# A change to a kernel

A Trainium2 kernel in raw Bass. Each change is traced through the code before it is run; then its result is given, and at the end why.

## The inputs

From the reference program:

~~~python
D_MODEL = 1024
BATCH = 1
SEQ = 256
DEPTH = 1
DEC_BATCH = 8
DEC_SEQ = 8
PAST_LEN = 2048
PAGE_SIZE = 128
MIX_WIDTH = D_MODEL
POOL_WIDTH = MIX_WIDTH // 2
GMLP_WIDTH = MIX_WIDTH - POOL_WIDTH
POOL_WINDOWS = (2, 4, 8, 16)
N_POOL_GROUPS = len(POOL_WINDOWS)
POOL_GROUP = POOL_WIDTH // N_POOL_GROUPS
POOL_HIST = max(POOL_WINDOWS) - 1
CHUNK = 128
N_GMLP_HEADS = 4
GMLP_HEAD = GMLP_WIDTH // N_GMLP_HEADS
IN_WIDTH = POOL_WIDTH + 2 * GMLP_WIDTH
N_EXPERT_GROUPS = 4
EXPERTS_PER_GROUP = 8
N_EXPERTS = N_EXPERT_GROUPS * EXPERTS_PER_GROUP
TOP_K_INNER = 2
D_EXPERT = D_MODEL // 2
PLE_DIM = 256
EPS = 1e-6
kernel_name = 'hybrid_pool_gmlp_hmoe_decode_step'
_drawn_inputs = setup_inputs
def setup_inputs(seed: int = 0) -> dict:
    key = jax.random.key(seed)
    ks = jax.random.split(key, 32)
    f = jnp.float32
    nrm = lambda k, shape, s: jax.random.normal(k, shape, f) * s
    gain = lambda k, shape: 1.0 + 0.05 * jax.random.normal(k, shape, f)
    return {
        'x_prompt': nrm(ks[0], (BATCH, SEQ, D_MODEL), 1.0),
        'x_sample': nrm(ks[1], (DEC_BATCH, DEC_SEQ, D_MODEL), 1.0),
        'state_pool': nrm(ks[2], (DEPTH, DEC_BATCH, POOL_HIST, POOL_WIDTH), 0.5),
        'p_prompt': nrm(ks[3], (DEPTH, BATCH, SEQ, PLE_DIM), 1.0),
        'p_sample': nrm(ks[4], (DEPTH, DEC_BATCH, DEC_SEQ, PLE_DIM), 1.0),
        'g_mix': gain(ks[5], (DEPTH, D_MODEL)),
        'w_in': nrm(ks[6], (DEPTH, D_MODEL, IN_WIDTH), D_MODEL ** -0.5),
        'w_pool': nrm(ks[7], (DEPTH, N_POOL_GROUPS, POOL_GROUP, POOL_GROUP), POOL_GROUP ** -0.5),
        'pool_scale': gain(ks[8], (DEPTH, POOL_WIDTH)),
        'g_v': gain(ks[9], (DEPTH, GMLP_WIDTH)),
        'b_v': nrm(ks[10], (DEPTH, GMLP_WIDTH), 0.02),
        'w_spatial': nrm(ks[11], (DEPTH, N_GMLP_HEADS, CHUNK, CHUNK), CHUNK ** -0.5),
        'b_spatial': gain(ks[12], (DEPTH, N_GMLP_HEADS, CHUNK)),
        'w_out': nrm(ks[13], (DEPTH, MIX_WIDTH, D_MODEL), MIX_WIDTH ** -0.5),
        'g_ffn': gain(ks[14], (DEPTH, D_MODEL)),
        'w_rg': nrm(ks[15], (DEPTH, D_MODEL, N_EXPERT_GROUPS), D_MODEL ** -0.5),
        'b_rg': nrm(ks[16], (DEPTH, N_EXPERT_GROUPS), 0.01),
        'w_re': nrm(ks[17], (DEPTH, D_MODEL, N_EXPERTS), D_MODEL ** -0.5),
        'b_re': nrm(ks[18], (DEPTH, N_EXPERTS), 0.01),
        'w_eg': nrm(ks[19], (DEPTH, N_EXPERTS, D_MODEL, D_EXPERT), D_MODEL ** -0.5),
        'w_eu': nrm(ks[20], (DEPTH, N_EXPERTS, D_MODEL, D_EXPERT), D_MODEL ** -0.5),
        'w_ed': nrm(ks[21], (DEPTH, N_EXPERTS, D_EXPERT, D_MODEL), D_EXPERT ** -0.5),
        'w_ple': nrm(ks[22], (DEPTH, PLE_DIM, D_MODEL), PLE_DIM ** -0.5),
        'g_ple': gain(ks[23], (DEPTH, D_MODEL)),
        'w_ple_gate': nrm(ks[24], (DEPTH, D_MODEL, D_MODEL), D_MODEL ** -0.5),
        'g_final': gain(ks[25], (D_MODEL,)),
    }
def setup_inputs(seed=0):
    import zlib
    import numpy as np
    out = dict(_drawn_inputs(seed))
    spreads = {}
    factors = {'b_v': 2.726, 'b_rg': 4.766, 'b_re': 5.126, 'g_ple': 7.73}
    for name, (base, spread) in spreads.items():
        noise = np.random.default_rng([zlib.crc32(name.encode()), seed]).standard_normal(out[name].shape)
        drawn = base * np.exp(spread * noise) if base else spread * noise
        out[name] = __import__('jax').numpy.asarray(drawn.astype(out[name].dtype))
    for name, factor in factors.items():
        out[name] = (out[name] * factor).astype(out[name].dtype)
    return out
~~~

## The kernel

This version passes the check below. Parts that the changes do not touch are left out, as marked.

~~~python
from contextlib import ExitStack
import numpy as np
import concourse.bass as bass
from concourse import mybir
from concourse.alu_op_type import AluOpType as ALU
ACT = mybir.ActivationFunctionType
AX = mybir.AxisListType
F32 = mybir.dt.float32
F32R = mybir.dt.float32r
BF16 = mybir.dt.bfloat16
I32 = mybir.dt.int32
U32 = mybir.dt.uint32
P = 128
D = 1024
KC = D // P
SEQ, DEC_B, DEC_L = 256, 8, 8
NS = DEC_B * DEC_L
NT = SEQ + NS
TILES = 3
ROWS = [P, P, NS]
W = 512
NG = 4
# ... lines 23 to 26 left out
NE = 32
# ... lines 28 to 30 left out
SLOTS = 48
# ... lines 32 to 45 left out
def need(eng, sem, value):
    if not (isinstance(value, int) and value <= 0):
        eng.wait_ge(sem, value)
def chain(eng, sem):
    count = [0]
    def link(ins):
        count[0] += 1
        ins.then_inc(sem, 1)
        eng.wait_ge(sem, count[0])
    return link
def build(nc, x_prompt, x_sample, state_pool, p_prompt, p_sample, g_mix, w_in, w_pool, pool_scale,
# ... lines 57 to 60 left out
    with ctx:
        ctx.enter_context(nc.allow_non_contiguous_dma(reason="small transposed weights"))
        def sem(name):
            return ctx.enter_context(nc.semaphore(name))
# ... lines 65 to 85 left out
        place = sb("place", [P, TILES, NE])
        tok = sb("tok", [P, TILES, 3], BF16)
        e_row = sb("e_row", [P, NE])
        row_in = sb("row_in", [SLOTS, NE + 2], I32)
        row_out = sb("row_out", [SLOTS, NE + 2], I32)
# ... lines 91 to 93 left out
        with ExitStack() as mixer:
            def sa(name, shape, dt=F32):
                return sb(name, shape, dt, mixer)
            perm = sa("perm", [P, TILES, KC, P])
            nT = sa("nT", [P, KC, TILES * P])
            mixT = sa("mixT", [P, KC, NT])
            vt = sa("vt", [P, TILES, W])
            g_row = sa("g_row", [P, D])
# ... lines 102 to 111 stand in the diff
            xr = sb("xr", [P, KC, 2, 2, HALF], F32R, experts)
            xz = sb("xz", [P, 2, 2, P], F32, experts)
            h32 = sb("h32", [P, 4, P], F32, experts)
            hr = sb("hr", [P, 4, 2, HALF], F32R, experts)
# ... lines 116 to 119 left out
        p_tok = mixT[:, 0:3, 0:PLE]
# ... lines 121 to 126 left out
        bd_raw, bd = (small_w[0:NS, a:a + NG * NS].rearrange("p (h t) -> p h t", h=NG)
                      for a in (3 * W, 3 * W + NG * NS))
# ... lines 129 to 131 left out
        bst = cols[:, 84:84 + 6 * TILES].rearrange("p (t s) -> p t s", t=TILES)
        mv = cols[:, 84 + 6 * TILES:84 + 8 * TILES].rearrange("p (t s) -> p t s", t=TILES)
# ... lines 134 to 140 stand in the diff
        junk = win[:, :, :, :].rearrange("p a g n -> p (a g n)")[:, 0:TILES * D].rearrange(
            "p (t d) -> p t d", t=TILES)
        zp = ext[:, :, HIST:EXT_S]
        zs = ext[:, :, EXT_S:EXT].rearrange("p g (b n) -> p g b n", b=DEC_B)
# ... lines 145 to 158 stand in the diff
            a = taken[0]
            taken[0] += n
            assert taken[0] <= NG * EXT
# ... lines 162 to 165 left out
        em, oh1, oh2, tmp = take_t(NE), take_t(NE), take_t(NE), take_t(NE)
# ... lines 167 to 171 left out
        before, ones_b = low_ones[:, 0, :], low_ones[:, 1, :]
# ... lines 173 to 179 stand in the diff
        setup_in, wpl_in = sem("setup_in"), sem("w_pool_in")
# ... lines 181 to 185 left out
        vec_c, pass_c = sem("vector_chain"), sem("pass_chain")
        sq, ms, rt_s = sem("squares_summed"), sem("mean_squares"), sem("roots")
        normed, nT_s, nT_f = sem("rows_normed"), sem("normed_transposed"), sem("transposes_copied")
# ... lines 189 to 192 left out
        v_ms, v_rt, v_n, v_out = sem("v_variance"), sem("v_root"), sem("v_normed"), sem("v_stored")
# ... lines 194 to 199 stand in the diff
        ex_in, ex2_in = sem("group_shifted"), sem("second_shifted")
        iota_s, sel_r, idx_s, rows_r, most_r = (sem(n) for n in (
            "slot_numbers", "selection_ready", "slots_picked", "slot_rows_ready", "most_ready"))
        pads = sem("pads_zeroed")
        turns = sem("pool_turns")
# ... lines 205 to 213 left out
        gate_in, gl_in = sem("gate_in"), sem("last_gains_in")
        h2_s, sq2, ms2, rt2, nrm2 = (sem(n) for n in (
            "moe_added", "squares2", "mean_squares2", "roots2", "rows_gained"))
        tr2, cp2, gt_s, sig_s, h3_s, y_s, out_s = (sem(n) for n in (
            "transposed2", "copied2", "gate_done", "sigmoid_done", "h_final", "y_ready", "y_stored"))
        block = ctx.enter_context(nc.Block())
        def over_pass(eng, one_pass):
            one_pass(0)
            eng.wait_ge(most_r, 1)
            busiest = eng.value_load(most[0:1, 0:1], min_val=0, max_val=NT)
# ... lines 224 to 244 left out
        def _(sp):
# ... lines 246 to 281 left out
            def store_mixer():
# ... lines 283 to 289 left out
                sp.dma_start(new_vchunk[0].rearrange("b l w -> (b l) w"), vt[0:NS, 2, :]).then_inc(v_out, 16)
            def store_hn():
                for t, r in enumerate(ROWS):
                    sp.wait_ge(normed, 3 + t + 1)
                    sp.dma_start(hn_rows[t * P:t * P + r, :],
                                 perm[0:r, t].rearrange("p k q -> p (k q)")).then_inc(hn_out, 16)
            def first_round(n, i, q, first, last):
                for slot, tenant, count, kind, e in ((0, a_s, NG, 0, 0), (1, v_s, TILES, 1, 0),
                                                     (5, pl_s, NG, 2, 0), (3, wo_s, TILES, 0, 1),
                                                     (4, wo_s, TILES, 1, 1)):
                    sp.wait_ge(tenant, count)
# ... lines 301 to 312 left out
            for s in range(2):
                sp.wait_ge(unit_done, UNITS * (PAIRS - 1) + 2 * (3 + s) + 2)
                sp.dma_start(ring[:, 3 + s, :], w_gate_v[:, 4 * D * s:4 * D * (s + 1)]).then_inc(gate_in, 16)
# ... lines 316 to 319 left out
            sp.wait_ge(y_scat, 16 * NE)
            for t, r in enumerate(ROWS):
                for c in range(2):
                    sp.dma_start(ring[0:r, c, t * D:(t + 1) * D],
                                 moe_rows[c * NT + t * P:c * NT + t * P + r, :]).then_inc(moe_in[t], 16)
# ... lines 325 to 332 left out
        def _(pool):
# ... lines 334 to 347 left out
            link(nc.gpsimd.iota(e_row[:, :], [[1, NE]], base=0, channel_multiplier=0,
# ... lines 349 to 353 left out
            nc.gpsimd.memset(ones, 1.0).then_inc(const_s, 1)
# ... lines 355 to 361 stand in the diff
            nc.gpsimd.affine_select(out=wsT[:, :, :], in_=wsT[:, :, :], compare_op=ALU.is_ge, fill=0.0,
# ... lines 363 to 371 left out
            link(nc.gpsimd.tensor_copy(tok[:, :, 0:2], tok_f))
            nc.gpsimd.affine_select(out=before, in_=ones_b, compare_op=ALU.is_gt, fill=0.0, base=0,
                                    pattern=[[1, P]], channel_multiplier=-1).then_inc(const_s, 1)
            def slot_numbers():
                nc.gpsimd.iota(sel_s, [[1, SLOTS], [0, NE]], base=0, channel_multiplier=0,
                               allow_small_or_imprecise_dtypes=True).then_inc(iota_s, 1)
            def gather(x, i):
                need(pool, x_done, x)
                pool.sem_inc(turns, 1)
# ... lines 381 to 383 left out
                pool.sem_inc(turns, 1)
                for e in range(2):
                    nc.gpsimd.indirect_dma_start(
                        xg[e * SLOTS:(e + 1) * SLOTS, :], None, hn_rows,
                        bass.IndirectOffsetOnAxis(cur[:, e:e + 1].bitcast(U32), 0),
                        bounds_check=NT - 1, oob_is_err=False).then_inc(x_gath, 16)
            def scatter(x, i):
                need(pool, y_scat, x * 16)
                pool.sem_inc(turns, 1)
# ... lines 393 to 395 left out
                pool.sem_inc(turns, 1)
                nc.gpsimd.indirect_dma_start(
# ... lines 398 to 403 stand in the diff
                    for e in range(2):
# ... lines 405 to 410 left out
            def one_pass(q):
                if isinstance(q, int):
                    pool.wait_ge(normed, 6)
                slot_numbers()
                if isinstance(q, int):
                    pool.wait_ge(lg_s, 1)
                    zero(xr[:, :, :, :, SLOTS:HALF].bitcast(F32), xz[:, :, :, SLOTS:P],
                         h32[:, :, SLOTS:P], hr[:, :, :, SLOTS:HALF].bitcast(F32))
# ... lines 419 to 426 stand in the diff
                nc.gpsimd.memset(spare[:, 0:1], 0.0).then_inc(pass_done, 1)
                pool.wait_ge(pass_done, q + 1)
                pool.sem_inc(turns, 1)
# ... lines 430 to 432 left out
        def _(pe):
            mm = nc.tensor.matmul
            def tr(out, in_):
                k = in_.shape[0]
                return nc.tensor.transpose(out, in_, ident[0:k, 0:k])
            pe.wait_ge(ident_s, 1)
            def transposes(t, r, bank, m):
                for k in range(KC):
                    last = tr(ps[:, bank + k // 4, (k % 4) * P:(k % 4) * P + m], perm[0:m, t, k, :])
                return last
            for t, r in enumerate(ROWS):
# ... lines 444 to 446 left out
                transposes(t, r, 4 + 2 * (t % 2), r).then_inc(nT_s, 1)
            w_a, w_v, w_u = (ring[:, s, :].rearrange("p (k n) -> p k n", k=KC) for s in range(3))
            pe.wait_ge(nT_f, 3)
            pe.wait_ge(raw_in[0], 16)
            for g in range(NG):
                for k in range(KC):
                    last = mm(ps[:, 4 + g, 0:NT], w_a[:, k, g * P:(g + 1) * P], nT[:, k, 0:NT],
# ... lines 454 to 472 left out
            for t, r in enumerate(ROWS):
                for k in range(KC):
                    last = mm(ps[0:r, t, :], nT[:, k, t * P:t * P + r], w_v[:, k, :],
                              start=k == 0, stop=k == KC - 1)
# ... lines 477 to 479 left out
            for g in range(NG):
                if g:
                    pe.wait_ge(a_f, g)
                for k in range(KC):
                    last = mm(ps[:, 3 + g, 0:NT], w_u[:, k, g * P:(g + 1) * P], nT[:, k, 0:NT],
                              start=k == 0, stop=k == KC - 1)
# ... lines 486 to 489 left out
            for g in range(NG):
                last = tr(ps[0:NS, 0, g * NS:(g + 1) * NS], bd_raw[:, g, :])
            last.then_inc(set_s, 1)
            for g in range(NG):
                tr(ps[0:HIST, 7, g * P:(g + 1) * P], ext[:, g, EXT_S - HIST:EXT_S])
            for g in range(NG):
                last = tr(ps[0:NS, 2, g * P:(g + 1) * P], a_new[:, g, :])
            last.then_inc(hst_s, 1)
            pe.wait_ge(wsp_f, 2)
            pe.wait_ge(v_n, 3)
# ... lines 500 to 505 stand in the diff
                    out = ps[:, g // 2, (g % 2) * SEQ + c * P:(g % 2) * SEQ + (c + 1) * P]
                    mm(out, vt[:, c, g * P:(g + 1) * P], wsT[:, g, :], start=True, stop=False)
                    mm(out, ones, bsp[:, g, :], start=False, stop=True)
                out = ps[:, 3, g * NS:(g + 1) * NS]
                mm(out, vt[0:NS, 2, g * P:(g + 1) * P], bd[:, g, :], start=True, stop=False)
                last = mm(out, ones, bss[:, g * NS:(g + 1) * NS], start=False, stop=True)
# ... lines 512 to 516 left out
            for g in range(NG):
                mm(ps[:, 4 + g, 0:NT], wpl[:, g, :], mixT[:, g, :], start=True, stop=True).then_inc(pl_s, 1)
# ... lines 519 to 523 left out
            def w_out_product(t, r):
                for half in range(2):
                    for k in range(KC):
                        w = ring[:, 3 + k // 4, (k % 4) * D + half * BLOCK:(k % 4) * D + (half + 1) * BLOCK]
                        last = mm(ps[0:r, 2 * t + half, :], mixT[:, k, t * P:t * P + r], w,
                                  start=k == 0, stop=k == KC - 1)
# ... lines 530 to 555 stand in the diff
                    pe.wait_ge(ple_in, 16)
                    pe.wait_ge(nT_f, 6)
                need(pe, ple_f, n - 1 if n > 3 else 0)
                for k in range(2):
                    done = mm(ps[0:ROWS[t], ple_bank[n], :], pT[:, k, t * P:t * P + ROWS[t]],
# ... lines 561 to 567 stand in the diff
                for c in range(t + 1):
                    mm(ps[:, PLACES, t * NE:(t + 1) * NE], before if c == t else ones_b, memb[:, c, :],
                       start=c == 0, stop=c == t)
            for c in range(TILES):
# ... lines 572 to 589 stand in the diff
                    last = tr(p_x[:, k // 4, (k % 4) * P:(k % 4) * P + 2 * SLOTS],
                              xg[:, k * P:(k + 1) * P])
                last.then_inc(x_done, 1)
            def multiply(n, u, first, last):
                pe.wait_ge(lo_ready, n * UNITS + u + 1)
                slot, e, down = u // 2, u // 6, u % 6 >= 4
                for b in range(UBLOCKS):
# ... lines 597 to 606 left out
                    if b < SBLOCKS:
                        mm(out, parts, hi[:, u % HI_RING, cut], start=begin, stop=False)
                        done = mm(out, parts, lo[:, u % LO_RING, cut], start=False, stop=end)
                    else:
                        done = mm(out, z, ring[:, slot, blk * BLOCK:(blk + 1) * BLOCK],
                                  start=begin, stop=end)
                done.then_inc(unit_done, counted(u, first, last))
            def turn_hidden(x):
                if isinstance(x, int) and x == 0:
                    pe.wait_ge(ple_f, 6)
                pe.wait_ge(gu_copied, 2 * x + 2)
                need(pe, hr_ready, x)
                for c in range(2):
                    for j in range(4):
                        done = mm(p_t[:, c, j, :], gu[:, c, j, :], fold[:, :], start=True, stop=True)
                done.then_inc(t_done, 1)
            def step(n, i, q, first, last):
# ... lines 624 to 626 left out
                for u in range(UNITS):
                    if not has(u, first, last):
# ... lines 629 to 632 left out
                    if u == 10:
                        turn_x(n + 1)
                        pe.wait_ge(hr_ready, x + 1)
                        need(pe, y_added, x)
# ... lines 637 to 667 stand in the diff
            def norm(t, r, col, s_sq, s_ms, s_rt, base):
# ... lines 669 to 673 left out
            for t, r in enumerate(ROWS):
                act.wait_ge(x_in[t], 16)
# ... lines 676 to 683 stand in the diff
            act.dma_start(rt[:, :, NG:NG + NE], w_re[0].rearrange("(p k) n -> p k n", k=KC)).then_inc(small_in, 16)
# ... lines 685 to 687 left out
            for t, r in enumerate(ROWS):
# ... lines 689 to 692 left out
            for g in range(NG):
# ... lines 694 to 696 left out
                acti(mixT[:, NG + g, :], ps[:, 3 + g, 0:NT], ACT.Gelu_apprx_tanh).then_inc(u_f, 1)
            act.wait_ge(set_s, 2)
            acti(bd, ps[0:NS, 0, 0:NG * NS].rearrange("p (h t) -> p h t", h=NG), ACT.Copy).then_inc(wsp_f, 1)
            act.wait_ge(small_in, 48)
            for g in range(NG):
                act.wait_ge(pl_s, g + 1)
                acti(mixT[:, g, :], ps[:, 4 + g, 0:NT], ACT.Copy, scale=psc[:, g:g + 1]).then_inc(pl_f, 1)
            for t, r in enumerate(ROWS):
# ... lines 705 to 710 left out
            def copy_ple(n):
                t, half = n // 2, n % 2
                act.wait_ge(ple_s, n + 1)
                acti(ple[0:ROWS[t], t, half * BLOCK:(half + 1) * BLOCK], ps[0:ROWS[t], ple_bank[n], :],
                     ACT.Copy).then_inc(ple_f, 1)
# ... lines 716 to 727 left out
            def high_w(n, i, q, u, first, last):
# ... lines 729 to 734 left out
                acti(hi[:, u % HI_RING, :], ring[:, u // 2, off:off + SPLIT],
                     ACT.Copy).then_inc(hi_ready, counted(u, first, last))
            def copy_gu(n, x, u):
                c = (u % 6) // 2
                act.wait_ge(unit_done, n * UNITS + u + 1)
                if c == 0:
                    need(act, t_done, x)
                acti(gu[:, c, :, :].rearrange("p j q -> p q j"),
                     p_gu[:, c, :].rearrange("p (q j) -> p q j", j=4), ACT.Copy).then_inc(gu_copied, 1)
            def silu(x):
                act.wait_ge(t_done, x + 1)
                need(act, hr_ready, x)
                acti(sg[:, :, :], p_t[:, 0], ACT.Silu).then_inc(silu_done, 1)
            def step(n, i, q, first, last):
                x = (q * PAIRS + i) * 2
                def high(*units):
                    for u in units:
                        high_w(n, i, q, u, first, last)
                if not first:
                    copy_gu(n - 1, x - 1, 9)
# ... lines 755 to 769 stand in the diff
                    high_x(n)
                    high(0, 1, 2)
                if not first:
                    copy_y(x - 2, (n - 1) * UNITS + 12)
                if not last:
                    high(3)
                if not first:
                    silu(x - 1)
                    high(4, 5)
                if not last:
                    copy_gu(n, x, 1)
                    high(6, 7)
                    copy_gu(n, x, 3)
                    high(8, 9)
                if not first:
                    copy_y(x - 1, n * UNITS + 6)
                if not last:
                    high(10)
                    silu(x)
                    high(11)
# ... lines 790 to 793 left out
            for t, r in enumerate(ROWS):
                act.wait_ge(h2_s, 2 * t + 2)
                norm(t, r, 0, sq2, ms2, rt2, 0)
            for t, r in enumerate(ROWS):
                act.wait_ge(scale2, t + 1)
                sig = (mixT[0:r, :, :].rearrange("p a b -> p (a b)") if t != 1 else win_flat[0:r, :])[:, 0:D]
                for half in range(2):
                    act.wait_ge(gt_s, 2 * t + half + 1)
# ... lines 802 to 810 left out
        def _(dve):
            V = nc.vector
            link = chain(dve, vec_c)
            def mean_square(t, r, col, s_sq, s_ms, base):
                dve.wait_ge(s_sq, base + t + 1)
                V.tensor_scalar(stat[0:r, col + 1, t:t + 1], stat[0:r, col, t:t + 1], 1.0 / D, EPS,
                                ALU.mult, ALU.add).then_inc(s_ms, 1)
            def norm_rows(t, r, col, s_sq, s_ms, s_rt, base, gain, out, done):
# ... lines 819 to 822 left out
                if out is None:
                    out = perm[0:r, t].rearrange("p k q -> p q k")
                    src = src.rearrange("p (q k) -> p q k", k=KC)
                    g = g.rearrange("p (q k) -> p q k", k=KC)
                V.scalar_tensor_tensor(out=out, in0=src, scalar=stat[0:r, col + 3, t:t + 1], in1=g,
                                       op0=ALU.mult, op1=ALU.mult).then_inc(done, 1)
            def copy_turned(t, m, bank):
                V.tensor_copy(nT[:, :, t * P:t * P + m],
# ... lines 831 to 837 stand in the diff
                norm_rows(t, r, 0, sq, ms, rt_s, 0, g_row, None, normed)
            for t, r in enumerate(ROWS):
                dve.wait_ge(nT_s, t + 1)
                copy_turned(t, r, 4 + 2 * (t % 2))
# ... lines 842 to 846 left out
            for g in range(NG):
                dve.wait_ge(a_s, g + 1)
                V.tensor_copy(zp[:, g, :], ps[:, 4 + g, 0:SEQ])
                V.tensor_copy(a_new[:, g, :], ps[:, 4 + g, SEQ:NT])
                V.tensor_copy(zs[:, g, :, HIST:EXT_B],
                              ps[:, 4 + g, SEQ:NT].rearrange("p (b l) -> p b l", b=DEC_B)).then_inc(a_f, 1)
            dve.wait_ge(pT_s, 1)
            for k in range(2):
                for t, r in enumerate(ROWS):
# ... lines 856 to 882 left out
            for t, r in enumerate(ROWS):
# ... lines 884 to 886 left out
                V.tensor_scalar(stat[0:r, 5, t:t + 1], mv[0:r, t, 1:2], EPS, None, ALU.add).then_inc(v_ms, 1)
# ... lines 888 to 890 left out
            for t, r in enumerate(ROWS):
# ... lines 892 to 894 left out
                V.tensor_tensor(vt[0:r, t, :], vt[0:r, t, :], bv_row[0:r], ALU.add).then_inc(v_n, 1)
            dve.wait_ge(hst_s, 1)
            V.tensor_copy(hp_out, ps[0:HIST, 7, :]).then_inc(hst_f, 1)
            V.tensor_copy(hs_out, ps[0:NS, 2, :]).then_inc(hst_f, 1)
# ... lines 899 to 901 left out
            V.tensor_tensor(mixT[:, NG:KC, 0:SEQ], mixT[:, NG:KC, 0:SEQ],
                            ps[:, 0:2, :].rearrange("p b (g s) -> p (b g) s", g=2), ALU.mult).then_inc(sp_f, 1)
            V.tensor_tensor(mixT[:, NG:KC, SEQ:NT], mixT[:, NG:KC, SEQ:NT],
                            ps[:, 3, 0:NG * NS].rearrange("p (g s) -> p g s", g=NG), ALU.mult).then_inc(sp_f, 1)
            dve.wait_ge(hst_out, 32)
            dve.wait_ge(g_row_in, 32)
            for t, r in enumerate(ROWS):
                dve.wait_ge(wo_s, t + 1)
                V.tensor_tensor(h[0:r, t, :].rearrange("p (b n) -> p b n", b=2),
                                h[0:r, t, :].rearrange("p (b n) -> p b n", b=2),
                                ps[0:r, 2 * t:2 * t + 2, :], ALU.add).then_inc(h_s, 1)
                if t:
# ... lines 914 to 921 stand in the diff
                return a.rearrange("p t (g e) -> p t g e", g=NG)
            numbers = e_row[:, :].unsqueeze(1).to_broadcast([P, TILES, NE])
# ... lines 924 to 930 stand in the diff
                last = V.max(out=top[:, t, :], in_=grp[:, t, :])
# ... lines 932 to 938 left out
            link(V.tensor_scalar(pen, pen, -1.0, BIG, ALU.add, ALU.mult))
            for t in range(TILES):
                last = V.tensor_tensor(groups(em)[:, t], groups(le)[:, t],
                                       pen[:, t, :].unsqueeze(2).to_broadcast([P, NG, NE // NG]), ALU.add)
# ... lines 943 to 951 left out
            V.tensor_tensor(oh1, numbers, bc(top_n[:, :, 0:1], NE), ALU.is_equal)
            link(V.tensor_tensor(oh2, numbers, bc(top_n[:, :, 1:2], NE), ALU.is_equal))
            link(V.tensor_tensor(memb, oh1, oh2, ALU.add))
            V.memset(memb[NS:P, 2, :], 0.0).then_inc(memb_s, 1)
            dve.wait_ge(memb_s, 1)
            link(V.tensor_scalar(tmp, memb, -NOWHERE, NOWHERE, ALU.mult, ALU.add))
            link(V.tensor_copy(tok[:, :, 2:3], top_n[:, :, 1:2]))
            dve.wait_ge(pos_s, 1)
            link(V.tensor_tensor(place[:, :, :], tmp,
                                 ps[:, PLACES, 0:TILES * NE].rearrange("p (t e) -> p t e", t=TILES), ALU.add))
            def choose(e_end):
                for t in range(TILES):
                    last = V.tensor_tensor(
                        sel[:, t, :, 0:e_end], sel_s[:, :, 0:e_end],
                        place_b[:, t, 0:e_end].unsqueeze(1).to_broadcast([P, SLOTS, e_end]), ALU.is_equal)
                last.then_inc(sel_r, 1)
            def first_slots(q, step):
                dve.wait_ge(iota_s, q + 1)
                step(V.tensor_copy(place_b, place[:, :, :]))
                choose(2)
                dve.wait_ge(idx_s, 2 * q + 1)
# ... lines 973 to 979 stand in the diff
                out = ps[0:SLOTS, IDX, 0:3 * NE].rearrange("p (e c) -> p e c", c=3)
                step(V.tensor_scalar(r_a, out[:, :, 0], float(EMPTY), None, ALU.add))
                step(V.tensor_tensor(r_a, r_a, out[:, :, 1], ALU.add))
                step(V.tensor_tensor(r_b, out[:, :, 2], e_row[0:SLOTS, :], ALU.is_equal))
                V.tensor_copy(row_in[:, 0:NE], r_a)
                V.scalar_tensor_tensor(out=row_out[:, 0:NE], in0=r_b, scalar=float(NT), in1=r_a,
                                       op0=ALU.mult, op1=ALU.add).then_inc(rows_r, 1)
            first_slots(0, link)
            link(V.tensor_reduce(m_1[:, 0, :], ps[:, PLACES, TILES * NE:(TILES + 1) * NE], AX.X, ALU.max))
# ... lines 989 to 991 left out
            link(V.tensor_reduce(s_g, grp_w, AX.X, ALU.add))
            dve.wait_ge(e2_s, 1)
            link(V.tensor_scalar(m_1, e_2, 1.0, None, ALU.add))
# ... lines 995 to 997 left out
            def low_x(x):
                dve.wait_ge(xhi_done, x + 1)
                src = p_x.rearrange("p b (k s) -> p (b k) s", s=P)
                for e in range(2):
# ... lines 1002 to 1004 left out
                    last = V.tensor_copy(xz[:, :, e, 0:SLOTS], src[:, UBLOCKS - 1:KC:UBLOCKS, cut])
                last.then_inc(xr_ready, 1)
            def add_y(x):
                dve.wait_ge(y_copied, x + 1)
# ... lines 1009 to 1014 stand in the diff
                off = (u % 2) * UBLOCKS * BLOCK
                V.tensor_tensor(lo[:, u % LO_RING, :], ring[:, u // 2, off:off + SPLIT],
                                hi[:, u % HI_RING, :].bitcast(F32),
                                ALU.subtract).then_inc(lo_ready, counted(u, first, last))
            def hidden(x, units):
                dve.wait_ge(silu_done, x + 1)
                need(dve, unit_done, units)
# ... lines 1022 to 1027 left out
            def step(n, i, q, first, last):
                x = (q * PAIRS + i) * 2
                def low(*units):
                    for u in units:
                        low_w(n, u, first, last)
                if isinstance(n, int) and n == 0:
                    dve.wait_ge(v_out, 16)
# ... lines 1035 to 1049 stand in the diff
                if not last:
                    low(6, 7, 8, 9)
                if not first:
                    add_y(x - 1)
                if not last:
                    low(10)
                    hidden(x, n * UNITS + 6)
                    low(11)
            def one_pass(q):
                if not isinstance(q, int):
                    count = [0]
                    each = 6
                    def step_q(ins):
                        count[0] += 1
                        ins.then_inc(pass_c, 1)
# ... lines 1065 to 1072 stand in the diff
            dve.wait_ge(gl_in, 32)
            for t, r in enumerate(ROWS):
                dve.wait_ge(moe_in[t], 32)
                for c in range(2):
                    V.scalar_tensor_tensor(out=h[0:r, t, :], in0=ring[0:r, c, t * D:(t + 1) * D],
                                           scalar=cw[0:r, c, t:t + 1], in1=h[0:r, t, :], op0=ALU.mult,
                                           op1=ALU.add).then_inc(h2_s, 1)
                    dve.wait_ge(h2_s, 2 * t + c + 1)
                V.tensor_tensor(perm[0:r, t].rearrange("p k q -> p q k"),
                                h[0:r, t, :].rearrange("p (q k) -> p q k", k=KC),
                                ring[0:r, 5, 0:D].rearrange("p (q k) -> p q k", k=KC), ALU.mult).then_inc(nrm2, 1)
# ... lines 1084 to 1087 left out
                V.tensor_copy(nT[:, :, t * P:t * P + r],
                              ps[:, 6:8, :].rearrange("p b (k s) -> p (b k) s", s=P)[:, :, 0:r]).then_inc(cp2, 1)
            for t, r in enumerate(ROWS):
                sig = (mixT[0:r, :, :].rearrange("p a b -> p (a b)") if t != 1 else win_flat[0:r, :])[:, 0:D]
                for half in range(2):
                    cut = slice(half * BLOCK, (half + 1) * BLOCK)
                    dve.wait_ge(sig_s, 2 * t + half + 1)
                    link(V.tensor_tensor(ple[0:r, t, cut], ple[0:r, t, cut], sig[:, cut], ALU.mult))
                    V.tensor_tensor(h[0:r, t, cut], h[0:r, t, cut], ple[0:r, t, cut], ALU.add).then_inc(h3_s, 1)
                norm_rows(t, r, 8, sq2, ms2, rt2, 3, ring[:, 5, D:2 * D], ple[0:r, t, :], y_s)
_INS = ['x_prompt', 'x_sample', 'state_pool', 'p_prompt', 'p_sample', 'g_mix', 'w_in', 'w_pool',
        'pool_scale', 'g_v', 'b_v', 'w_spatial', 'b_spatial', 'w_out', 'g_ffn', 'w_rg', 'b_rg', 'w_re',
# ... lines 1100 to 1116 left out
~~~

## The check

Each version is built for the chip and then run in the instruction-level simulator with its race detector on. The run must end, and the outputs must be finite and agree with the reference within bounds. A version can fail by a data race, a semaphore race, a deadlock, NaN or inf, wrong values, a read of memory that it has not written, or a refusal by the build. The simulator fills memory that was never written with NaN and refuses most reads of bytes that still belong to an earlier tile.

## Change 1, to the kernel above

~~~diff
--- before.py
+++ after.py
@@ -102,10 +102,12 @@
             wsT = sa("wsT", [P, NG, P])
             rt = sa("rt", [P, KC, NG + NE])
             cols = sa("cols", [P, 4 + 4 * 16 + 16 + 6 * TILES + 2 * TILES])
-            rows = sa("rows", [1, P + NG * P + NG * NS + NG + NE])
+            rows = sa("rows", [1, P + NG * P + NG * NS])
+            sa("spacer", [P, 36])
             ext = sa("ext", [P, NG, EXT])
             win = sa("win", [P, 2, NG, EXT])
             low_ones = sa("low_ones", [P, 2, P], BF16)
+            b_col = sa("b_col", [NG + NE, 1])
         with ExitStack() as experts:
             hi = sb("hi", [P, HI_RING, SPLIT], F32R, experts)
             lo = sb("lo", [P, LO_RING, SPLIT], F32R, experts)
@@ -134,7 +136,7 @@
         ones = rows[0:1, 0:P]
         bsp = rows[0:1, P:P + NG * P].rearrange("p (h t) -> p h t", h=NG)
         bss = rows[0:1, P + NG * P:P + NG * (P + NS)]
-        b_rt = rows[0:1, P + NG * (P + NS):P + NG * (P + NS) + NG + NE]
+        lgT = mixT[:, :, :].rearrange("p a b -> p (a b)")[0:NG + NE, 0:TILES * P]
         hp_out = perm[0:HIST, 0].rearrange("p a b -> p (a b)")[:, 0:W]
         a_new = perm[:, 0, NG:KC, 0:NS]
         hs_out = perm[0:NS, 1].rearrange("p a b -> p (a b)")[:, 0:W]
@@ -145,14 +147,15 @@
         ple_bank = (0, 1, 2, 3, 2, 3)
         win_flat = win[:, :, :, :].rearrange("p a g n -> p (a g n)")
         n_sel = TILES * SLOTS * NE // 2
-        sel = win_flat[:, 0:n_sel].bitcast(BF16).rearrange("p (t s e) -> p t s e", t=TILES, s=SLOTS)
-        at = n_sel + SLOTS * NE // 2
-        sel_s = win_flat[:, n_sel:at].bitcast(BF16).rearrange("p (s e) -> p s e", s=SLOTS)
+        memb = win_flat[:, 0:TILES * NE // 2].bitcast(BF16).rearrange("p (t e) -> p t e", t=TILES)
+        at = 436
         place_b = win_flat[:, at:at + TILES * NE // 2].bitcast(BF16).rearrange("p (t e) -> p t e", t=TILES)
         at += TILES * NE // 2
-        memb = win_flat[:, at:at + TILES * NE // 2].bitcast(BF16).rearrange("p (t e) -> p t e", t=TILES)
-        at += TILES * NE // 2
         r_a, r_b = (win_flat[0:SLOTS, at + n * NE:at + (n + 1) * NE] for n in range(2))
+        at += 2 * NE
+        sel = win_flat[:, at:at + n_sel].bitcast(BF16).rearrange("p (t s e) -> p t s e", t=TILES, s=SLOTS)
+        at += n_sel
+        sel_s = win_flat[:, at:at + SLOTS * NE // 2].bitcast(BF16).rearrange("p (s e) -> p s e", s=SLOTS)
         ext_flat = ext[:, :, :].rearrange("p g n -> p (g n)")
         taken = [NG * EXT - 588]
         def take(n, parts=P):
@@ -173,7 +176,7 @@
         tok_f = cols[:, 68:68 + 2 * TILES].rearrange("p (t c) -> p t c", t=TILES)
         ps = ctx.enter_context(nc.psum_tensor("ps", [P, 8, 512], F32))
         p_gu, p_t, p_y, p_x = ps[:, 0:2, :], ps[:, 2, :], ps[:, 3:5, :], ps[:, 5:7, :]
-        IDX, FIRST_IDX, LOGITS, PLACES = 7, 4, 6, 5
+        IDX, FIRST_IDX, LOGITS, LOGIT_ROWS, PLACES = 7, 4, 6, 7, 5
         p_t = p_t[:, 0:2 * 4 * SLOTS].rearrange("p (g j s) -> p g j s", g=2, j=4)
         x_in = [sem(f"x_in{t}") for t in range(TILES)]
         g_row_in, p_in, small_in, row_in_s = sem("g_row_in"), sem("p_in"), sem("small_in"), sem("bias_in")
@@ -194,6 +197,7 @@
         hst_s, hst_f, hst_out = sem("hist_transposed"), sem("hist_rows_copied"), sem("hist_stored")
         pooled, pl_s, pl_f = sem("pooled"), sem("pool_mixed"), sem("pool_scaled")
         sp_s, sp_f, wo_s, h_s = sem("spatial_done"), sem("gated"), sem("w_out_done"), sem("h_ready")
+        lgT_s, lgT_f, b_in = sem("logits_by_column"), sem("logits_biased"), sem("router_bias_in")
         hn_out, hist_kept = sem("hn_stored"), sem("hist_kept")
         lg_s, ge_s, e2_s, memb_s, pos_s = (sem(n) for n in (
             "logits_done", "group_exp", "second_exp", "members_ready", "places_done"))
@@ -355,7 +359,7 @@
             pool.wait_ge(wsp_f, 2)
             nc.gpsimd.affine_select(out=bd, in_=bd, compare_op=ALU.is_ge, fill=0.0, base=0,
                                     pattern=[[0, NG], [1, NS]], channel_multiplier=-1).then_inc(bd_ready, 1)
-            pool.wait_ge(row_in_s, 48)
+            pool.wait_ge(row_in_s, 16)
             nc.gpsimd.tensor_copy(
                 bss.rearrange("p (h b l) -> p h b l", h=NG, b=DEC_B),
                 bsp[:, :, 0:DEC_L].unsqueeze(2).to_broadcast([1, NG, DEC_B, DEC_L])).then_inc(bd_ready, 1)
@@ -398,6 +402,9 @@
                     moe_rows, bass.IndirectOffsetOnAxis(cur[:, 2:3].bitcast(U32), 0), yo[:, :], None,
                     bounds_check=2 * NT - 1, oob_is_err=False).then_inc(y_scat, 16)
             def step(n, i, q, first, last):
+                if first:
+                    pool.wait_ge(rows_r, 2 * q + 2)
+                    pool.sem_inc(turns, 1)
                 if not last:
                     gather(n + 1, i + 1)
                 if not first:
@@ -419,8 +426,6 @@
                 pool.wait_ge(rows_r, 2 * q + 1)
                 pool.sem_inc(turns, 1)
                 gather(q * ROUNDS, 0)
-                pool.wait_ge(rows_r, 2 * q + 2)
-                pool.sem_inc(turns, 1)
                 over_rounds(pool, q, step)
                 pool.wait_ge(y_scat, (q + 1) * (16 * NE))
                 pool.sem_inc(turns, 1)
@@ -500,6 +505,7 @@
             pe.wait_ge(ws_masked, 1)
             pe.wait_ge(bd_ready, 2)
             pe.wait_ge(const_s, 3)
+            pe.wait_ge(row_in_s, 16)
             pe.wait_ge(u_f, 1)
             for g in range(NG):
                 for c in range(2):
@@ -530,26 +536,27 @@
                 last.then_inc(wo_s, 1)
             def turn_hn(t, r):
                 pe.wait_ge(normed, 3 + t + 1)
-                transposes(t, r, (6, 0, 2)[t], P).then_inc(nT_s, 1)
-            def logits(t):
+                transposes(t, r, (6, 0, 2)[t], r).then_inc(nT_s, 1)
+            def logits(t, r):
                 pe.wait_ge(nT_f, 3 + t + 1)
-                out = ps[:, LOGITS, t * (NG + NE):(t + 1) * (NG + NE)]
                 for k in range(KC):
-                    mm(out, nT[:, k, t * P:(t + 1) * P], rt[:, k, :], start=k == 0, stop=False)
-                last = mm(out, ones, b_rt, start=False, stop=True)
-                if t == TILES - 1:
-                    last.then_inc(lg_s, 1)
+                    last = mm(ps[0:NG + NE, LOGITS, t * P:t * P + r], rt[:, k, :], nT[:, k, t * P:t * P + r],
+                              start=k == 0, stop=k == KC - 1)
+                last.then_inc(lgT_s, 1)
             w_out_product(0, P)
             w_out_product(1, P)
             turn_hn(0, P)
             w_out_product(2, NS)
             turn_hn(1, P)
             pe.wait_ge(small_in, 48)
-            pe.wait_ge(row_in_s, 48)
-            logits(0)
+            logits(0, P)
+            logits(1, P)
             turn_hn(2, NS)
-            logits(1)
-            logits(2)
+            logits(2, NS)
+            pe.wait_ge(lgT_f, 1)
+            for t in range(TILES):
+                last = tr(ps[:, LOGIT_ROWS, t * (NG + NE):(t + 1) * (NG + NE)], lgT[:, t * P:(t + 1) * P])
+            last.then_inc(lg_s, 1)
             def ple_product(n):
                 t, half = n // 2, n % 2
                 if n == 0:
@@ -561,7 +568,6 @@
                               w_ple_sb[:, k, half * BLOCK:(half + 1) * BLOCK], start=k == 0, stop=k == 1)
                 done.then_inc(ple_s, 1)
             ple_product(0)
-            ple_product(1)
             pe.wait_ge(memb_s, 1)
             pe.wait_ge(const_s, 4)
             for t in range(TILES):
@@ -572,18 +578,14 @@
                 last = mm(ps[:, PLACES, TILES * NE:(TILES + 1) * NE], ones_b, memb[:, c, :],
                           start=c == 0, stop=c == TILES - 1)
             last.then_inc(pos_s, 1)
-            ple_product(2)
-            def pick_slots(q):
-                for n, (bank, experts_n) in enumerate(((FIRST_IDX, 2), (IDX, NE))):
-                    pe.wait_ge(sel_r, 2 * q + n + 1)
-                    for e in range(experts_n):
-                        for t in range(TILES):
-                            last = mm(ps[0:SLOTS, bank, 3 * e:3 * e + 3], sel[:, t, :, e], tok[:, t, :],
-                                      start=t == 0, stop=t == TILES - 1)
-                    last.then_inc(idx_s, 1)
-                    if isinstance(q, int) and n == 0:
-                        ple_product(3)
-                        ple_product(4)
+            def pick_slots(q, n):
+                bank, experts_n = ((FIRST_IDX, 2), (IDX, NE))[n]
+                pe.wait_ge(sel_r, 2 * q + n + 1)
+                for e in range(experts_n):
+                    for t in range(TILES):
+                        last = mm(ps[0:SLOTS, bank, 3 * e:3 * e + 3], sel[:, t, :, e], tok[:, t, :],
+                                  start=t == 0, stop=t == TILES - 1)
+                last.then_inc(idx_s, 1)
             def turn_x(x):
                 pe.wait_ge(x_gath, (x + 1) * 32)
                 for k in range(KC):
@@ -637,31 +639,39 @@
                     if not last and u == 6:
                         turn_hidden(x)
                     multiply(n, u, first, last)
+                    if first and u == 1:
+                        pick_slots(q, 1)
                 if not last:
                     turn_hidden(x + 1)
             def one_pass(q):
-                pick_slots(q)
+                pick_slots(q, 0)
+                if isinstance(q, int):
+                    for n in (1, 2, 3):
+                        ple_product(n)
                 pe.wait_ge(most_r, 1)
                 turn_x(q * ROUNDS)
                 if isinstance(q, int):
+                    ple_product(4)
                     ple_product(5)
                 pe.wait_ge(pads, 1)
                 over_rounds(pe, q, step)
             over_pass(pe, one_pass)
-            for t, r in enumerate(ROWS):
+            def turn_rows(t, r):
                 pe.wait_ge(nrm2, t + 1)
-                if t:
-                    pe.wait_ge(cp2, t)
+                need(pe, cp2, t)
                 transposes(t, r, 6, r).then_inc(tr2, 1)
+            turn_rows(0, P)
+            pe.wait_ge(gate_in, 32)
+            for t, r in enumerate(ROWS):
                 pe.wait_ge(cp2, t + 1)
-                if t == 0:
-                    pe.wait_ge(gate_in, 32)
                 for half in range(2):
                     for k in range(KC):
                         w = ring[:, 3 + k // 4, (k % 4) * D + half * BLOCK:(k % 4) * D + (half + 1) * BLOCK]
                         last = mm(ps[0:r, 2 * t + half, :], nT[:, k, t * P:t * P + r], w,
                                   start=k == 0, stop=k == KC - 1)
                     last.then_inc(gt_s, 1)
+                    if half == 0 and t < TILES - 1:
+                        turn_rows(t + 1, ROWS[t + 1])
         @block.scalar
         def _(act):
             acti = nc.scalar.activation
@@ -676,8 +686,8 @@
                 norm(t, r, 0, sq, ms, rt_s, 0)
             act.dma_start(wpl, w_pool[0].rearrange("g c d -> c g d")).then_inc(wpl_in, 16)
             act.dma_start(bsp, b_spatial).then_inc(row_in_s, 16)
-            act.dma_start(b_rt[:, 0:NG], b_rg).then_inc(row_in_s, 16)
-            act.dma_start(b_rt[:, NG:NG + NE], b_re).then_inc(row_in_s, 16)
+            act.dma_start(b_col[0:NG, :], b_rg.rearrange("o n -> n o")).then_inc(b_in, 16)
+            act.dma_start(b_col[NG:NG + NE, :], b_re.rearrange("o n -> n o")).then_inc(b_in, 16)
             act.dma_start(gv_row, g_v.partition_broadcast(P).rearrange("q o d -> q (o d)")).then_inc(gvb_in, 16)
             act.dma_start(bv_row, b_v.partition_broadcast(P).rearrange("q o d -> q (o d)")).then_inc(gvb_in, 16)
             act.dma_start(rt[:, :, 0:NG], w_rg[0].rearrange("(p k) n -> p k n", k=KC)).then_inc(small_in, 16)
@@ -755,15 +765,14 @@
                 if isinstance(n, int) and n == 0:
                     act.wait_ge(hn_out, 16 * TILES)
                     act.wait_ge(lg_s, 1)
+                    high(0)
                     copy_ple(0)
-                    copy_ple(1)
-                    high(0)
-                    copy_ple(2)
-                    copy_ple(3)
                     high(1)
-                    copy_ple(4)
+                    for m in (1, 2, 3):
+                        copy_ple(m)
                     act.wait_ge(pads, 1)
                     high_x(n)
+                    copy_ple(4)
                     copy_ple(5)
                     high(2)
                 elif not last:
@@ -831,7 +840,6 @@
                               ps[:, bank:bank + 2, :].rearrange("p b (k s) -> p (b k) s", s=P)[:, :, 0:m]
                               ).then_inc(nT_f, 1)
             link(V.memset(stat[:, :, :], 1.0))
-            link(V.memset(perm[NS:P, 2], 0.0))
             link(V.memset(ext[:, :, 0:HIST], 0.0))
             dve.wait_ge(g_row_in, 16)
             for t, r in enumerate(ROWS):
@@ -914,8 +922,13 @@
                     dve.wait_ge(nT_s, 3 + t)
                     copy_turned(t - 1, P, (6, 0)[t - 1])
                 norm_rows(t, r, 8, sq, ms, rt_s, 3, g_row, None, normed)
+            V.memset(lgT[:, NT:TILES * P], 0.0)
             dve.wait_ge(nT_s, 6)
-            copy_turned(2, P, 2)
+            copy_turned(2, NS, 2)
+            dve.wait_ge(lgT_s, TILES)
+            dve.wait_ge(b_in, 32)
+            V.tensor_scalar(lgT[:, 0:NT], ps[0:NG + NE, LOGITS, 0:NT], b_col[:, :], None,
+                            ALU.add).then_inc(lgT_f, 1)
             def bc(a, n):
                 return a.to_broadcast([P, TILES, n])
             def groups(a):
@@ -924,7 +937,7 @@
             link(V.memset(grp[:, :, NG:8], -BIG))
             dve.wait_ge(const_s, 4)
             dve.wait_ge(lg_s, 1)
-            out = ps[:, LOGITS, 0:TILES * (NG + NE)].rearrange("p (t n) -> p t n", t=TILES)
+            out = ps[:, LOGIT_ROWS, 0:TILES * (NG + NE)].rearrange("p (t n) -> p t n", t=TILES)
             lg, le = out[:, :, 0:NG], out[:, :, NG:NG + NE]
             link(V.tensor_copy(grp[:, :, 0:NG], lg))
             for t in range(TILES):
@@ -973,7 +986,6 @@
                 out = ps[0:SLOTS, FIRST_IDX, 0:6].rearrange("p (e c) -> p e c", c=3)
                 step(V.tensor_scalar(r_a[:, 0:2], out[:, :, 0], float(EMPTY), None, ALU.add))
                 V.tensor_tensor(row_in[:, 0:2], r_a[:, 0:2], out[:, :, 1], ALU.add).then_inc(rows_r, 1)
-                choose(NE)
             def all_slots(q, step):
                 dve.wait_ge(idx_s, 2 * q + 2)
                 dve.wait_ge(cur_in, q * ROUNDS + 1)
@@ -1009,6 +1021,7 @@
                 need(dve, y_scat, x * 16)
                 V.tensor_tensor(yo[:, :].rearrange("p (b n) -> p b n", b=2), p_y[0:SLOTS, :, :],
                                 yc[:, :].rearrange("p (b n) -> p b n", b=2), ALU.add).then_inc(y_added, 1)
+            steps = [link]
             def low_w(n, u, first, last):
                 dve.wait_ge(hi_ready, n * UNITS + u + 1)
                 wait_for_buffer(dve, n, u, last, LO_RING)
@@ -1035,15 +1048,20 @@
                     dve.wait_ge(wo_s, 3)
                     low(0, 1)
                     low_x(0)
-                    all_slots(0, link)
+                    choose(NE)
                     low(2)
                 elif not last:
                     low_x(q * PAIRS + i)
-                    low(0, 1, 2)
+                    low(0, 1)
+                    if first:
+                        choose(NE)
+                    low(2)
                 if not first:
                     add_y(x - 2)
                 if not last:
                     low(3)
+                if first:
+                    all_slots(q, steps[0])
                 if not first:
                     hidden(x - 1, n * UNITS)
                     low(4, 5)
@@ -1065,8 +1083,7 @@
                         dve.wait_ge(pass_c, (q - 1) * each + count[0])
                     step_q(V.tensor_scalar(place[:, :, :], place[:, :, :], float(-SLOTS), None, ALU.add))
                     first_slots(q, step_q)
-                    all_slots(q, step_q)
-                    assert count[0] == each
+                    steps[0] = step_q
                 over_rounds(dve, q, step)
             over_pass(dve, one_pass)
             V.memset(spare[:, 1:2], 0.0).then_inc(experts_done, 1)
~~~

### Trace

1. Hunks in order.
- `rows` loses 36 words, a `spacer` of 36 words follows it, and `b_col` [36,1] is added at the end of the mixer set.
- `b_rt` goes; `lgT` is a [36, 384] view of `mixT`.
- The `win` views move: `memb` 0:48, `place_b` 436:484, `r_a`/`r_b` 484:548, `sel` 548:2852, `sel_s` 2852:3620.
- `LOGIT_ROWS` = bank 7; new semaphores `lgT_s`, `lgT_f`, `b_in`.
- The Pool wait on `row_in_s` becomes 16. Its wait for `rows_r` 2q+2 moves into the first `step`.
- PE: `row_in_s` 16 before the spatial product, transposed logits, split `pick_slots`, reordered `ple_product`, and `turn_rows` in the gate.
- ACT: bias DMAs to `b_col`; order of `high` and `copy_ple`.
- DVE: the `perm` memset goes; `lgT` bias; `choose(NE)` and `all_slots` move into `step`; `steps[0]` is added.

2. Do the `win` views fit? EXT is 15+256+8·23 = 455, so `win` has 2·4·455 = 3640 words. `sel_s` ends at 2852+768 = 3620. They fit and are disjoint: 48 ≤ 436, 484, 548, 2852.

3. Why 436, and does an expert buffer overlay `sel`? The mixer buffers, by printed shape and ignoring padding, put `win` at byte 59696, so word 436 is byte 61440. The `take` area starts 588 words before the end of `ext`, at 57344. Those 588+436 words are 1024, a 4096-byte span. That suits an expert buffer ending at 61440, but lines 116 to 119 are left out, so this is only consistent, not shown. `memb` alone lies inside the span. Its PE readers precede `pos_s`, and its DVE reader `tmp` precedes `choose(2)`. Expert data are gathered or multiplied only after `rows_r` and `sel_r`, which follow. The spacer keeps `ext` and `win` where they were.

4. Does `junk` still hit these words? `junk` covers 0:3072. The iota into `sel_s` follows `pool.wait_ge(normed, 6)`, and `memb` is written by DVE after its own six `norm_rows`; those depend on the ACT squares through `s_sq`. Ordered.

5. `lgT` overlays `mixT`. Last readers: `w_out_product`, ended by `wo_s` 3. DVE waits `wo_s` t+1 for t=2 before `V.memset(lgT[:, NT:TILES * P], 0.0)`. Closed. The memset carries no increment, but the later `tensor_scalar` raises `lgT_f`; the Trainium skill states that the VectorE queue is strict FIFO, so PE sees both.

6. Logit shapes: `rt[:, k, :]` [128,36] stationary, `nT` [128,r] moving, out [36,r] in bank 6 at t·128. Three closed groups in turn on disjoint columns; a later start clears bits, not data, as the Trainium skill's PSUM page says. Tile 2 uses 64 columns, and `copy_turned(2, NS, 2)` writes just those; nothing printed reads `nT` 320:384 or `perm[64:,2]`, so the removed memset is not missed.

7. PE/DVE waits. DVE t=1 waits `nT_s` 4 (`turn_hn(0)`), t=2 waits 5 (`turn_hn(1)`) and copies, giving `nT_f` 5. PE issues `turn_hn(1)` before `logits(1)`, which needs `nT_f` 5; `norm_rows(2)` then gives `normed` 6, `turn_hn(2)`, `nT_s` 6, `nT_f` 6, `logits(2)`, `lgT_s` 3, `lgT_f` 1, `lg_s`. No cycle. `logits(0)` overwrites bank 6 after `nT_f` 4, when tile 0's banks 6 and 7 have been read.

8. The bias: the two ACT DMAs sum to 32 on `b_in`, the awaited total. `b_col[:, :]` is [36,1] fp32 on partitions 0:36, matching the PSUM input. The transposes take [36,128] with `ident[0:36,0:36]` to [128,36] in bank 7. Columns 320:384 are zeros, so padded tokens get zero logits where they had the bias. Can ties there matter? `V.memset(memb[NS:P, 2, :], 0.0)` removes them from `place` by NOWHERE; the values stay finite.

9. Bank 7 is later written by `pick_slots(q, 1)`. It waits `sel_r` 2q+2, raised by DVE's `choose(NE)`, after all DVE routing reads. An ACT reader could lie in lines 716 to 727, left out; ACT's `high_x` covers one issued before it, and precedes `low_x` and `choose`. Closed.

10. The `row_in_s` total is now 16, from the `bsp` DMA alone; Pool and PE both wait 16. No printed wait for 48 on it remains.

11. First step, q=0. ACT: `high(0)`, `copy_ple(0)`, `high(1)`, copies 1 to 3, pads, `high_x`, copies 4, 5, `high(2)`. PE: products 0, places, `pick_slots(0,0)`, products 1 to 3, `turn_x`, product 4 (needs `ple_f` 3), 5 (needs 4). Copies 0 to 3 need `ple_s` 4, given before `turn_x`. `high_x` needs `x_done`, given before product 4. No cycle. Products 4 and 5 reuse banks 2 and 3, whose copies are numbers 3 and 4. May the first units overwrite banks 0 and 1 early, now that `high(0)` precedes `copy_ple(0)`? PE has passed `ple_f` 4 in product 5, so both were copied. Bank 2 as `p_t` waits `ple_f` 6.

12. DVE then: `low(0,1)`, `low_x(0)`, `choose(NE)`, `low(2)`, `low(3)`, `all_slots`. PE: units 0 and 1, then `pick_slots(0,1)`. `low(0,1)` and `low_x(0)` come before `low(2)`, so a buffer wait in `low(2)` or `low(3)` on units 0 or 1 can be met. `idx_s` 2 then frees `all_slots`, `rows_r` becomes 2, Pool gathers round 1, and PE needs that only at u=10. No cycle. Units 2 and 3 do not depend on `all_slots`.

13. Pool's order of waits and `turns` increments: gather, wait 2q+2, increment, next gather. Moved into the first step, the sequence is the same. Scatters come only with `not first`, so after `row_out` is written.

14. A later pass: DVE does `low_x`, `low(0,1)`, `choose`, `low(2)`, `low(3)`, `all_slots(q, steps[0])`. `step_q` counts: place 1, `place_b` 2, `r_a` 3, then 4, 5, 6 in `all_slots`; `each` = 6 still holds. `steps[0]` is set before `over_rounds`. Whether the first step is traced once rests on lines 224 to 244, left out. The next iota into `sel_s` waits for the old pass's `y_scat`, which follows its `choose(NE)`.

15. Rewriting `sel[...,0:2]` in `choose(NE)`: `first_slots` waited `idx_s` 2q+1, so PE has read them. `row_in` 0:NE is overwritten after `cur_in` q·ROUNDS+1.

16. Gate: `turn_rows(0)`, then for t=0 `cp2` 1, half 0, `turn_rows(1)` (`nrm2` 2, `cp2` 1), half 1; t=1 needs `cp2` 2; t=2 has no further turn. The printed DVE lines reach `nrm2` and `cp2` with no wait on `gt_s`; lines 1084 to 1087 are left out. Products use banks 0 to 5, transposes 6 and 7, copied before reuse by `need(pe, cp2, t)`. `nT` columns per tile are disjoint.

17. Weighing: no fault followed to a failure. The riskiest new access is the late read of `sel` and `r_a` while experts already run; the 436-word offset keeps them beyond the span of step 3, and `sel_r`/`idx_s` order the engines. The remaining risk sits in left-out lines: expert buffer sizes and `over_rounds`. The forecast is that the version passes.

Verdict before the run: it passes the check (chance of passing: 82 in 100).

### Result

The version passed the check.

## Why change 1 passed

A near version failed with a data race:

~~~text
RaceCondition: Single-core race (core 0)
WRITE(hr) without proper synchronization with prior op READ(ext) which is DVE instruction #107, but this WRITE is only synchronized with DVE instructions through #102.
Prior Instruction I-2804 : DVE Max out=[dt.float32@ext_set+1680:[[1820, 128], [1, 8]]] in=[dt.float32@ext_set+1248:[[1820, 128], [1, 8]]]  update:S[vector_chain]++1
Current Instruction I-385 :  PL Memset out=[dt.float32@hr_set+432:[[512, 128], [64, 2], [1, 16]]] mode=Const constant=0  update:S[pads_zeroed]++1
~~~

From that version to this one:

~~~diff
--- before.py
+++ after.py
@@ -104,4 +104,5 @@
             cols = sa("cols", [P, 4 + 4 * 16 + 16 + 6 * TILES + 2 * TILES])
             rows = sa("rows", [1, P + NG * P + NG * NS])
+            sa("spacer", [P, 36])
             ext = sa("ext", [P, NG, EXT])
             win = sa("win", [P, 2, NG, EXT])
~~~

The easiest place to break was the overlay of the mixer set by the expert set. The first hunk shortens `rows` by 36 words; `sa("spacer", [P, 36])` gives them back, so `ext` keeps its address.

Summing the printed shapes (padding ignored), `ext` starts at word 13104. Its `take` area starts at word 1820 - 588 = 1232 of it, hence 14336. Without the spacer `ext` starts at 13068, and the Max input `ext_set+1248` is words 14316 to 14323. The message's `hr_set+432` pattern ends at word 512 of `hr`. If `hr` ends at 14336, its last 16 words are 14320 to 14335 and the two overlap. That base is inferred, not printed. With the spacer the Max reads from 14352, outside `hr`.

Pool zeroes the pad of `hr` after `pool.wait_ge(normed, 6)` and `pool.wait_ge(lg_s, 1)`, with no later wait printed. The Max is issued after DVE's own `dve.wait_ge(lg_s, 1)`. So `lg_s` cannot order the Max before the Memset; the message says the write is synchronized only through DVE instruction #102, and the Max is #107.

The rule, from the message: a write must be ordered after an earlier read of the same bytes. Here disjoint addresses keep the pair apart, with no semaphore. The near version on a chip is not run.

The trace in hindsight. The forecast was right. Step 3 decided it: it placed the `take` area at byte 57344 and said that the spacer holds `ext` and `win` in place. It did not find the pair that the spacer separates.

Step 3 is too narrow in "Expert data are gathered or multiplied only after `rows_r` and `sel_r`" as a closure for the overlay: Pool writes `xr`, `xz`, `h32` and `hr` already after `lg_s`. False in Step 3 is "`memb` alone lies inside the span": the span starts with the `take` area of `ext`.

Step 17 names `sel` and `r_a` as riskiest; the near run shows `hr` against `ext`. Steps 3, 9, 14 and 16 rested partly on left-out lines; the pass settles those doubts for the simulator only as far as the run executed those paths.

To carry over. When a change resizes a buffer that stands before overlaid ones, recompute where each view lands against the other set's buffers, and look for early writes such as pad zeroing that wait only for a signal raised before the old data are read.
